# A change to a kernel

A Trainium2 kernel in raw Bass. Each change is traced through the code before it is run; then its result is given, and at the end why.

## The inputs

From the reference program:

~~~python
D_MODEL = 1024
BATCH = 1
SEQ = 256
DEPTH = 2
DEC_BATCH = 8
DEC_SEQ = 16
PAST_LEN = 256
CHUNK = 64
N_HEADS = 16
HEAD_DIM = D_MODEL // N_HEADS
D_FF = 2816
CONV_K = 31
N_A = DEPTH // 2
N_B = DEPTH - N_A
N_SUB = 3
ALPHA = float((2 * DEPTH) ** 0.25)
BETA = float((8 * DEPTH) ** -0.25)
Q_BLOCK = 128
LN_EPS = 1e-5
kernel_name = 'yoco_conformer_fox_stream_step'
_drawn_inputs = setup_inputs
def setup_inputs(seed: int = 0) -> dict:
    key = jax.random.key(seed)
    ks = jax.random.split(key, 40)
    n = lambda i, shape, s: jax.random.normal(ks[i], shape, jnp.float32) * s
    D = D_MODEL
    return {
        'x_prompt': n(0, (BATCH, SEQ, D), 1.0),
        'x_sample': n(1, (DEC_BATCH, DEC_SEQ, D), 1.0),
        'cache_conv': n(2, (N_A, DEC_BATCH, CONV_K - 1, D), 0.5),
        'cache_k': n(3, (DEC_BATCH, PAST_LEN, N_HEADS, HEAD_DIM), 1.0),
        'cache_v': n(4, (DEC_BATCH, PAST_LEN, N_HEADS, HEAD_DIM), BETA),
        'cache_logf': jax.nn.log_sigmoid(3.0 + n(5, (DEC_BATCH, PAST_LEN, N_HEADS), 1.0)),
        'c_prompt': n(6, (BATCH, D), 1.0),
        'c_sample': n(7, (DEC_BATCH, D), 1.0),
        'w_ada': n(8, (DEPTH, D, N_SUB * 3 * D), 0.1 * D ** -0.5),
        'b_ada': n(9, (DEPTH, N_SUB * 3 * D), 0.01),
        'ln_g': 1.0 + n(10, (DEPTH, N_SUB, D), 0.01),
        'ln_b': n(11, (DEPTH, N_SUB, D), 0.01),
        'ffn_w_gate': n(12, (DEPTH, 2, D, D_FF), D ** -0.5),
        'ffn_w_up': n(13, (DEPTH, 2, D, D_FF), D ** -0.5),
        'ffn_w_down': n(14, (DEPTH, 2, D_FF, D), BETA * D_FF ** -0.5),
        'pw1_w': n(15, (N_A, D, 2 * D), D ** -0.5),
        'pw1_b': n(16, (N_A, 2 * D), 0.01),
        'dw_w': n(17, (N_A, CONV_K, D), CONV_K ** -0.5),
        'dw_b': n(18, (N_A, D), 0.01),
        'conv_ln_g': 1.0 + n(19, (N_A, D), 0.01),
        'conv_ln_b': n(20, (N_A, D), 0.01),
        'pw2_w': n(21, (N_A, D, D), BETA * D ** -0.5),
        'pw2_b': n(22, (N_A, D), 0.01),
        'w_ada_kv': n(23, (D, 2 * D), 0.1 * D ** -0.5),
        'b_ada_kv': n(24, (2 * D,), 0.01),
        'w_k': n(25, (D, D), D ** -0.5),
        'w_v': n(26, (D, D), BETA * D ** -0.5),
        'w_f': n(27, (D, N_HEADS), D ** -0.5),
        'b_f': jnp.linspace(1.0, 6.0, N_HEADS, dtype=jnp.float32) + n(28, (N_HEADS,), 0.01),
        'w_q': n(29, (N_B, D, D), D ** -0.5),
        'w_o': n(30, (N_B, D, D), BETA * D ** -0.5),
    }
def setup_inputs(seed=0):
    import zlib
    import numpy as np
    out = dict(_drawn_inputs(seed))
    spreads = {}
    factors = {'cache_logf': 8.0,
     'b_ada': 3.721,
     'pw1_b': 5.351,
     'dw_b': 8.0,
     'conv_ln_g': 8.0,
     'conv_ln_b': 8.0,
     'pw2_b': 7.823,
     'b_ada_kv': 3.964}
    for name, (base, spread) in spreads.items():
        noise = np.random.default_rng([zlib.crc32(name.encode()), seed]).standard_normal(out[name].shape)
        drawn = base * np.exp(spread * noise) if base else spread * noise
        out[name] = __import__('jax').numpy.asarray(drawn.astype(out[name].dtype))
    for name, factor in factors.items():
        out[name] = (out[name] * factor).astype(out[name].dtype)
    return out
~~~

## The kernel

This version passes the check below. Parts that the changes do not touch are left out, as marked.

~~~python
from contextlib import ExitStack
import numpy as np
import concourse.bass as bass
from concourse import mybir
F32 = mybir.dt.float32
F32R = mybir.dt.float32r
ALU = mybir.AluOpType
ACT = mybir.ActivationFunctionType
AX = mybir.AxisListType
P = 128
D = 1024
KT = D // P
SEQ = 256
DB, DS = 8, 16
T = SEQ + DB * DS
FF = 2816
FT = FF // P
PAST = 256
# ... lines 19 to 25 stand in the diff
NG = 1 + DB
ALPHA = float(4 ** 0.25)
EPS = 1e-5
UNIT = 1024
RING = 4
NB32 = T // 32
DOWN_K = ((0, 8), (8, 7), (15, 7))
FFN_UNITS = 2 * FT + 3 * KT
# ... lines 34 to 51 left out
def _par(name, n):
    PAR[name] = (PAR["_end"][1], n)
    PAR["_end"] = (0, PAR["_end"][1] + n)
PAR["_end"] = (0, 0)
_par("ln_g", 7 * KT)
_par("ln_b", 7 * KT)
_par("cln_g", KT)
_par("cln_b", KT)
_par("b_ada", KT * N_VEC)
# ... lines 61 to 66 stand in the diff
C_ID, C_ONES, C_SELH, C_MP, C_MS, C_HEAD = 0, 128, 256, 512, 640, 656
N_CONST = 664
R_SELH, R_MP, R_MS, R_HEAD = (P + c - C_SELH for c in (C_SELH, C_MP, C_MS, C_HEAD))
N_ROUND = P + N_CONST - C_SELH
NCUM, NCS = DB * NK + SEQ, DB * NK
NCX = H * NCUM // P
JOBS = (("p", 0), ("p", 1), ("s", 0), ("p", 2), ("s", 1), ("p", 3), ("s", 2), ("p", 4), ("s", 3), ("p", 5), ("s", 4),
# ... lines 74 to 92 left out
def build_program(nc, W, ADA0, ADA, par_d, con_d, x_d, c_d, conv_d, cw_d, kt_d, v_d, lf_d, wf_d,
                  y_o, kT_o, v_o, lf_o, conv_o, nc_d):
    with ExitStack() as ctx:
        place = [(nc.sbuf_base + 31) // 32 * 32]
        def at(name, shape, offset, dt=F32):
            return nc.alloc_sbuf_tensor_at(name, shape, dt, offset=offset)
        def sb(name, shape, dt=F32):
            n = int(np.prod(shape[1:])) * 4
# ... lines 101 to 103 left out
        def sem(name):
            return ctx.enter_context(nc.semaphore(name))
        xa = sb("xa", [P, KT, T])
        z = sb("z", [P, KT, T])
        hH = sb("hH", [P, KT, T], F32R)
        hL = sb("hL", [P, KT, T], F32R)
        raw = sb("raw", [P, RING, UNIT])
        wH = sb("wH", [P, RING, UNIT], F32R)
        wL = sb("wL", [P, RING, UNIT], F32R)
        araw = sb("araw", [P, 2, 2, 512])
        hid = place[0]
        hidH = sb("hidH", [P, FT, T], F32R)
        hidL = sb("hidL", [P, FT, T], F32R)
        BLK = KT * T * 4
# ... lines 118 to 125 stand in the diff
        assert o4 + 4 * KT * DB * HIST <= hid + 3 * BLK and KT * HIST * NG <= 16 * UW
        assert o4 + 48 * UW <= hid + 2 * FT * T * 4
        kvH = at("kvH", [P, KT, T], hid, F32R)
        kvL = at("kvL", [P, KT, T], hid + BLK, F32R)
        kv32 = at("kv32", [P, KT, T], hid + 2 * BLK)
        kF = at("kF", [P, KT, T], hid + 3 * BLK)
        vS = at("vS", [P, 3, D], hid + 4 * BLK)
        hH_off = hH.manual_sbuf_range[0]
        lfA = at("lfA", [H, NCUM], hH_off)
        lfS = lfA[:, 0:DB * NK].rearrange("h (b n) -> h b n", b=DB)
        lfP = lfA[:, DB * NK:NCUM]
        hL_off = hL.manual_sbuf_range[0]
        piece_at = {"raw": araw, "H": at("gapH", [P, 3, 2, 512], hH_off), "L": at("gapL", [P, 3, 2, 512], hL_off),
                    "D": at("gapD", [P, 6, 2, 512], hid), "E": at("gapE", [P, 4, 2, 512], hid + 4 * BLK)}
# ... lines 140 to 144 left out
        q32 = at("q32", [P, KT, T], hid)
        KA = at("KA", [P, KT, SEQ], hid + 12288)
        VA = at("VA", [P, 2, D], hid + 20480)
        qP = at("qP", [P, 2, 2, SEQ], hid + 28672)
        Kn = at("Kn", [P, KT, DB * DS], araw.manual_sbuf_range[0])
        KTb = at("KTb", [P, 2, KT, PAST], hid + 32768)
        Vb = at("Vb", [P, 2, 2, D], hid + 49152)
# ... lines 152 to 155 left out
        con = sb("con", [P, C_SELH])
# ... lines 157 to 167 left out
        tmp = sb("tmp", [P, 2, T])
        epS = sb("epS", [P, 2, DB * DS])
        zs = sb("zs", [P, T])
        rstd = sb("rstd", [P, T])
        mS = sb("mS", [P, T])
        vC = sb("vC", [P, 3, NB32])
        cS = sb("cS", [P, T])
# ... lines 175 to 186 left out
        ncX, ncXL = at("ncX", [P, NCX], sqs.manual_sbuf_range[0]), at("ncXL", [P, NCX], rstd.manual_sbuf_range[0])
        ncXH = at("ncXH", [P, NCX], mS.manual_sbuf_range[0], F32R)
        conS = at("conS", [P, N_CONST - C_SELH], sqb.manual_sbuf_range[0])
# ... lines 190 to 192 left out
        prS = [at("prS0", [P, NK], sg_off), at("prS1", [P, 512], sg_off + 4 * NK), at("prS2", [P, NK], hid + 65536),
# ... lines 194 to 196 left out
        gap_c = [at(f"gapC{i}", [P, 2, 512], offset) for i, offset in enumerate(
            (o4 + 48 * UW, hid + 4 * KT * UW, o4, sg.manual_sbuf_range[0]))]
        assert o4 + 48 * UW + 4096 <= hid + 2 * FT * T * 4 and o4 + 4096 <= hid + 3 * BLK
        ident = con[:, C_ID:C_ID + P]
        ones = con[:, C_ONES:C_ONES + P]
        bank = [ctx.enter_context(nc.psum_tensor(f"bank{i}", [P, 512], F32)) for i in range(8)]
        MEAN, VAR, ADB = bank[6], bank[4], bank[7]
        def pcol(name, c=0, n=1):
            a = PAR[name][0]
            return par[:, bass.ds(a + c, n)]
        par_in, wf_in, con_in, x_in, c_in, convc_in, lf_in, conv_out = (sem(n) for n in (
            "par_in", "wf_in", "con_in", "x_in", "c_in", "convc_in", "lf_in", "conv_out"))
        land_in = [sem(f"land_in{i}") for i in range(FIRST_CHUNKS)]
        w_in = [sem(f"w_in{i}") for i in range(RING)]
        w_hi = sem("w_hi")
        w_lo = sem("w_lo")
        w_used = sem("w_used")
        piece_in = {p: sem(f"{p}_in") for p in ("raw0", "raw1", *GAP_B, *GAP_C, *GAP_E, *GAP_F, "H0", "H1", "D0", "D1")}
        a0_mm, a0_tv, a0_mod = (sem(n) for n in ("a0_mm", "a0_tv", "a0_mod"))
        a_mm, a_tv, a_mod = (sem(n) for n in ("a_mm", "a_tv", "a_mod"))
        cact_ok, init_dve, init_pool = sem("cact_ok"), sem("init_dve"), sem("init_pool")
        z_ready = sem("z_ready")
        c_mm, cs_done, xc_done, xcp_done, y0_done = (sem(n) for n in (
            "c_mm", "cs_done", "xc_done", "xcp_done", "y0_done"))
        sq_done, sqs_done, ys_done, mean_ok, var_ok = (sem(n) for n in (
            "sq_done", "sqs_done", "ys_done", "mean_ok", "var_ok"))
        ms_done, sd_done = sem("ms_done"), sem("sd_done")
        vr_done, rs_done, zc_done, zn_done = (sem(n) for n in (
            "vr_done", "rs_done", "zc_done", "zn_done"))
        mt_done, vt_done, m2_done, rc_done = (sem(n) for n in ("mt_done", "vt_done", "m2_done", "rc_done"))
        ab0_done, ab_done, hp_done, hs1_done, hs_done, hh_done, hl_done, xa_done = (sem(n) for n in (
            "ab0_done", "ab_done", "hp_done", "hs1_done", "hs_done", "hh_done", "hl_done", "xa_done"))
        sm_done = sem("sm_done")
        gm_done = sem("gm_done")
        ep1_done = sem("ep1_done")
        sg_done = [sem(f"sg_done{i}") for i in range(4)]
        prod = [sem(f"prod{i}") for i in range(4)]
        hidh = [sem(f"hidh{i}") for i in range(4)]
        hidl = [sem(f"hidl{i}") for i in range(4)]
        hist_ok, sig_done, u_done, cv_mm, convst_ok = (sem(n) for n in (
# ... lines 237 to 243 stand in the diff
        nch_done, ncl_done, conr_done, ncp_in, ncs_in, ncr_done, ncx_in, ncx_out = (sem(n) for n in (
            "nch_done", "ncl_done", "conr_done", "ncp_in", "ncs_in", "ncr_done", "ncx_in", "ncx_out"))
        q_done, qp_done, qbd_done, nc_zero = (sem(n) for n in ("q_done", "qp_done", "qbd_done", "nc_zero"))
        ka_in, va_in, kn_in = sem("ka_in"), sem("va_in"), sem("kn_in")
        sk_in, sv_in = ([sem(f"{n}{i}") for i in range(2)] for n in ("sk_in", "sv_in"))
        turn_mm, turned = sem("turn_mm"), sem("turned")
        s_mm, nm_done, p_done, ri_done, pn_done, t_mm, pt_done, pv_mm, pv_free = (sem(n) for n in (
            "s_mm", "nm_done", "p_done", "ri_done", "pn_done", "t_mm", "pt_done", "pv_mm", "pv_free"))
        y_done = sem("y_done")
# ... lines 253 to 255 left out
        M_S0, M_S1, M_PW2, M_S2, M_KV, M_S3, M_S4, M_O, M_S5 = range(9)
        FFN_M = [M_S0, M_S2, M_S3, M_S5]
# ... lines 258 to 263 left out
        def streams(ap):
            return ap.rearrange("p k (b t) -> p k b t", b=DB)
# ... lines 266 to 269 left out
        def window(ap, q):
            return (ap[:, q:q + SEQ],
                    ap[:, HIST + SEQ:UROW].rearrange("p (b t) -> p b t", b=DB)[:, :, q:q + DS])
        def over_tokens(ap, k):
            return ap.unsqueeze(3).to_broadcast([P, k, DB, DS])
# ... lines 275 to 282 left out
        def shifted_rows(queue, d, t):
            for g in range(4):
                queue.dma_start(u4[32 * t:32 * t + 32, d % 3, g, 0:UR], uF[32 * g:32 * g + 32, d, t:t + UR])\
# ... lines 286 to 288 left out
        def _(sp):
# ... lines 290 to 304 left out
            def ffn(fi):
# ... lines 306 to 331 left out
                for m in range(24):
# ... lines 333 to 336 left out
                    elif late == 0 and t == 2 * n_down:
# ... lines 338 to 341 left out
                    if 10 <= m < 12:
                        piece(gap[0], m - 8)
                    elif 12 <= m < 16:
                        piece(gap[1], m - 12)
                    w_unit(u + 48 + m, m % RING)
                sp.wait_ge(w_used, u + FFN_UNITS)
                for kq in range(4):
# ... lines 349 to 368 stand in the diff
                if d > 2:
                    sp.wait_ge(cv_mm, d - 2)
                for t in range(2):
                    shifted_rows(sp, d, t)
                if d > 1:
                    sp.wait_ge(cv_mm, d - 1)
                    load_taps(d)
# ... lines 376 to 379 left out
            for i in range(4):
# ... lines 381 to 387 left out
                elif i == 3:
# ... lines 389 to 451 left out
            for b in range(2, DB):
# ... lines 453 to 471 left out
        def _(pool):
            g = nc.gpsimd
            g.memset(qbd[:], 0.0).then_inc(init_pool, 1)
            def center(n, q):
                pool.wait_ge(cs_done, n + 1)
                if q == 2:
                    pool.wait_ge(xa_done, KT * (n + (n == 0)))
                if q == 0:
                    g.tensor_tensor(z[:, 0, :], z[:, 0, :], cS[:], ALU.subtract).then_inc(y0_done, 1)
                else:
                    ks = slice(2 * q, 2 * q + 2)
                    g.tensor_tensor(xa[:, ks, :], xa[:, ks, :], cS[:].unsqueeze(1).to_broadcast([P, 2, T]),
                                    ALU.subtract).then_inc(xcp_done, 1)
            def add_tile(n, k):
                pool.wait_ge(z_ready, 2 + KT * n + k + 1)
                if k == 2:
                    g.tensor_tensor(zs[:], z[:, 1, :], z[:, 2, :], ALU.add).then_inc(ys_done, 1)
                elif k > 2:
                    pool.wait_ge(ys_done, 5 * n + k - 2)
                    g.tensor_tensor(zs[:], zs[:], z[:, k, :], ALU.add).then_inc(ys_done, 1)
            def add_square(n, k):
                pool.wait_ge(sq_done, KT * n + k + 1)
                if k == 1:
                    g.tensor_tensor(sqs[:], sqb[:, 0], sqb[:, 1], ALU.add).then_inc(sqs_done, 1)
                else:
                    pool.wait_ge(sqs_done, 6 * n + k - 1)
                    g.tensor_tensor(sqs[:], sqs[:], sqb[:, k % 2], ALU.add).then_inc(sqs_done, 1)
# ... lines 499 to 504 left out
            def modulate(mi):
                n, _, _, kv = MODS[mi]
                dst = kv32 if mi in (3, 4) else h32
                if mi > 0:
                    pool.wait_ge(ab_done, mi)
                for k0, nk in PARTS:
# ... lines 511 to 518 left out
                    g.tensor_tensor(dd, streams(z[:, ks, SEQ:T]),
                                    over_tokens(Am[:, mi % 2, ks, 1:NG], nk), ALU.mult).then_inc(hs1_done, nk)
                    pool.wait_ge(hs1_done, KT * mi + k0 + nk)
                    g.tensor_tensor(dd, dd, over_tokens(Bm[:, mi % 2, ks, 1:NG], nk), ALU.add)\
                        .then_inc(hs_done, nk)
            def residual(e):
                for k in range(KT):
                    c = e * KT + k
                    g.tensor_scalar(xa[:, k, :], z[:, k, :], gA[:, c:c + 1], bA[:, c:c + 1],
                                    ALU.mult, ALU.add).then_inc(xa_done, 1)
# ... lines 529 to 534 left out
            g.memset(uF[:, :, 0:HIST], 0.0).then_inc(hist_ok, 1)
            g.memset(uF[:, :, UROW:UW], 0.0).then_inc(hist_ok, 1)
            for k in range(KT):
                op = g.tensor_copy(uF[:, k, HIST + SEQ:UROW].rearrange("p (b t) -> p b t", b=DB)[:, :, 0:HIST],
# ... lines 539 to 545 left out
            for k in range(KT):
                g.tensor_copy(conv_st[:, k, 0:HIST], uF[:, k, SEQ:SEQ + HIST])
                op = g.tensor_copy(conv_st[:, k, HIST:].rearrange("p (b t) -> p b t", b=DB),
                                   uF[:, k, HIST + SEQ:UROW].rearrange("p (b t) -> p b t", b=DB)[:, :, DS:DS + HIST])
# ... lines 550 to 591 left out
        def _(act):
# ... lines 593 to 600 left out
            def shift(n):
                act.wait_ge(c_mm, n + 1)
                a.activation(cS[:], MEAN[:, 0:T], ACT.Copy, scale=float(KT)).then_inc(cs_done, 1)
            def square(n, k):
                if k == 0:
                    act.wait_ge(y0_done, n + 1)
                else:
                    act.wait_ge(z_ready, 2 + KT * n + k + 1)
# ... lines 609 to 611 left out
            def mean_square(n, following=None):
                act.wait_ge(mean_ok, n + 1)
                a.activation(mS[:], MEAN[:, 0:T], ACT.Copy).then_inc(ms_done, 1)
# ... lines 615 to 618 left out
            def split_h(m, mi, src, dst):
                if mi:
                    act.wait_ge(ab_done, mi)
                if mi in (1, 5):
                    act.wait_ge(a_mm, last_in("H", FFN_GAP[mi // 2]))
                for k0, nk in PARTS:
                    if mi is not None:
                        if mi == 0:
                            act.wait_ge(x_in, 16)
                            act.wait_ge(ab0_done, k0 // 2 + 1)
                        elif mi != 4:
                            act.wait_ge(zn_done, KT * MODS[mi][0] + k0 + nk)
                        if mi != 4:
                            for k in range(k0, k0 + nk):
                                a.activation(src[:, k, 0:SEQ], z[:, k, 0:SEQ], ACT.Identity,
                                             bias=Bm[:, mi % 2, k, 0:1], scale=Am[:, mi % 2, k, 0:1])\
                                    .then_inc(hp_done, 1)
                        act.wait_ge(hp_done, KT * mi + k0 + nk)
                        act.wait_ge(hs_done, KT * mi + k0 + nk)
                    a.activation(dst[:, k0:k0 + nk, :], src[:, k0:k0 + nk, :], ACT.Copy).then_inc(hh_done, nk)
                    if mi == 0 and k0 == 1:
                        for n in range(RING):
                            refill(n, n, wait_used=False)
            def ffn(fi):
                u = FFN_U[fi]
                def gate_up(i):
                    for j in range(2):
# ... lines 646 to 652 left out
                        a.activation(hidH[:, f, :], tmp[:, j, :], ACT.Copy).then_inc(hidh[fi], 1)
# ... lines 654 to 657 left out
                for dd in range(KT):
# ... lines 659 to 663 left out
                            square(n_ln, dd - 1)
                    if dd == 0:
                        shift(n_ln)
                    elif dd == 1:
                        square(n_ln, 0)
                square(n_ln, KT - 1)
                mean_square(n_ln, (ACT.Sigmoid, None, None, None)[fi])
# ... lines 671 to 680 stand in the diff
            for d in range(KT):
                j, n = d % 2, U_PW1 + 2 * d
                if d == 3:
                    shift(1)
                act.wait_ge(w_used, n + 2)
                act.wait_ge(u_done, d + 1)
                a.activation(sg[:, j, :], bank[2 * j + 1][:, 0:T], ACT.Sigmoid,
                             bias=pcol("pw1_b", KT + d)).then_inc(sig_done, 1)
# ... lines 689 to 703 left out
            for k0, nk in PARTS:
                act.wait_ge(zn_done, KT * 1 + k0 + nk)
                for k in range(k0, k0 + nk):
                    a.activation(h32[:, k, :], z[:, k, :], ACT.Silu, bias=pcol("cln_b", k),
                                 scale=pcol("cln_g", k)).then_inc(silu_done, 1)
                act.wait_ge(silu_done, k0 + nk)
                a.activation(hH[:, k0:k0 + nk, :], h32[:, k0:k0 + nk, :], ACT.Copy).then_inc(hh_done, nk)
            def projected(u, n_ln):
                for d in range(KT):
                    refill(u + RING + d, d % RING)
                    if d == 0:
                        shift(n_ln)
# ... lines 716 to 721 left out
            split_h(M_S2, 2, h32, hH)
            act.wait_ge(conv_out, 16)
            ffn(1)
            split_h(M_KV, 3, kv32, kvH)
# ... lines 726 to 737 left out
            split_h(M_S3, 4, kv32, hH)
# ... lines 739 to 749 left out
            split_h(M_S4, 5, h32, hH)
# ... lines 751 to 789 left out
            act.wait_ge(turned, DB)
            for k0, nk in PARTS:
                if k0 == 4:
                    act.wait_ge(pv_free, NJ)
                a.activation(hH[:, k0:k0 + nk, :], z[:, k0:k0 + nk, :], ACT.Copy).then_inc(hh_done, nk)
            projected(U_O, 5)
            split_h(M_S5, 6, h32, hH)
            ffn(3)
            for k in range(KT):
                c = 6 * KT + k
                act.wait_ge(zn_done, KT * 6 + max(k + 1, 2 * (k // 2) + 2 if k > 1 else 0))
                op = a.activation(z[:, k, :], z[:, k, :], ACT.Identity, bias=pcol("ln_b", c), scale=pcol("ln_g", c))
# ... lines 802 to 804 left out
        def _(dve):
# ... lines 806 to 811 left out
            def refill(n, slot):
                dve.wait_ge(w_hi, n + 1)
                v.tensor_tensor(wL[:, slot, :], raw[:, slot, :], wH[:, slot, :].bitcast(F32), ALU.subtract)\
                    .then_inc(w_lo, 1)
            def modulation(s, bank=ADB):
# ... lines 817 to 821 left out
                v.tensor_tensor(mods[:, bass.ds(k, 4), :], adaT[:, :, 0:NG],
                                pcol("b_ada", k, 4).unsqueeze(2).to_broadcast([P, 4, NG]), ALU.add).then_inc(a_mod, 1)
            def first_modulation(p):
# ... lines 825 to 831 left out
                v.tensor_tensor(mods[:, k:k + 2, :], adaT[:, 0:2, 0:NG],
                                pcol("b_ada", k, 2).unsqueeze(2).to_broadcast([P, 2, NG]), ALU.add).then_inc(a0_mod, 1)
            def center(n, k0, nk):
                dve.wait_ge(cs_done, n + 1)
                v.tensor_tensor(xa[:, k0:k0 + nk, :], xa[:, k0:k0 + nk, :],
                                cS[:].unsqueeze(1).to_broadcast([P, nk, T]), ALU.subtract).then_inc(xc_done, 1)
            def normalise(n, h=None, gap=(), second=bank[5]):
                def mean_out(k0, nk):
                    ks = slice(k0, k0 + nk)
                    v.tensor_tensor(z[:, ks, :], z[:, ks, :],
                                    mS[:].unsqueeze(1).to_broadcast([P, nk, T]), ALU.subtract)\
                        .then_inc(zc_done, nk)
                def scaled(k0, nk):
                    ks = slice(k0, k0 + nk)
                    dve.wait_ge(zc_done, KT * n + k0 + nk)
                    v.tensor_tensor(z[:, ks, :], z[:, ks, :],
                                    rstd[:].unsqueeze(1).to_broadcast([P, nk, T]), ALU.mult).then_inc(zn_done, nk)
                dve.wait_ge(ms_done, n + 1)
                v.transpose(mT[:].rearrange("p b c -> p (b c)"), mS[:]).then_inc(mt_done, 1)
                dve.wait_ge(mt_done, n + 1)
                v.tensor_tensor(vC[:, 0], mT[:, :, 0], mT[:, :, 0], ALU.mult).then_inc(m2_done, 1)
# ... lines 853 to 856 left out
                v.tensor_tensor(vC[:, 1], vT[:, :, 0], vC[:, 0], ALU.subtract).then_inc(vr_done, 1)
# ... lines 858 to 861 left out
                v.transpose(rstd[:].rearrange("p (b c) -> p b c", c=32),
# ... lines 863 to 886 left out
            def prepare_first(pair):
# ... lines 888 to 891 left out
                shift, scale = mods[:, 2 * pair:2 * pair + 2, :], mods[:, KT + 2 * pair:KT + 2 * pair + 2, :]
                gg = pcol("ln_g", 2 * pair, 2).unsqueeze(2).to_broadcast([P, 2, NG])
                bb = pcol("ln_b", 2 * pair, 2).unsqueeze(2).to_broadcast([P, 2, NG])
                step(v.scalar_tensor_tensor(Am[:, 0, ks], scale, 1.0, gg, ALU.add, ALU.mult))
                step(v.scalar_tensor_tensor(Bm[:, 0, ks], scale, 1.0, bb, ALU.add, ALU.mult))
                v.tensor_tensor(Bm[:, 0, ks], Bm[:, 0, ks], shift, ALU.add).then_inc(ab0_done, 1)
            def prepare(mi):
                _, e, vec, _ = MODS[mi]
                dve.wait_ge(a_mod, 1 + 2 * (vec + 2) - FIRST_CHUNKS // 2)
                shift, scale = mods[:, KT * vec:KT * vec + KT, :], mods[:, KT * vec + KT:KT * vec + 2 * KT, :]
                gg = pcol("ln_g", e * KT, KT).unsqueeze(2).to_broadcast([P, KT, NG])
                bb = pcol("ln_b", e * KT, KT).unsqueeze(2).to_broadcast([P, KT, NG])
                step(v.scalar_tensor_tensor(Am[:, mi % 2], scale, 1.0, gg, ALU.add, ALU.mult))
                step(v.scalar_tensor_tensor(Bm[:, mi % 2], scale, 1.0, bb, ALU.add, ALU.mult))
                v.tensor_tensor(Bm[:, mi % 2], Bm[:, mi % 2], shift, ALU.add).then_inc(ab_done, 1)
            def modulate(mi):
                dve.wait_ge(ab_done, mi)
                for k in range(KT):
                    v.tensor_scalar(kv32[:, k, 0:SEQ], z[:, k, 0:SEQ], Am[:, mi % 2, k, 0:1],
                                    Bm[:, mi % 2, k, 0:1], ALU.mult, ALU.add).then_inc(hp_done, 1)
            def rest(m, src, hi, lo, k0, nk):
                ks = slice(k0, k0 + nk)
                dve.wait_ge(hh_done, KT * m + k0 + nk)
                v.tensor_tensor(lo[:, ks, :], src[:, ks, :], hi[:, ks, :].bitcast(F32), ALU.subtract)\
                    .then_inc(hl_done, nk)
            def rest_h(m, src, hi, lo):
                for k0, nk in PARTS:
                    rest(m, src, hi, lo, k0, nk)
            def gate(r):
                vec = GATE_VEC[r]
                dve.wait_ge(a_mod, 1 + 2 * (vec + 1) - FIRST_CHUNKS // 2)
                v.tensor_scalar(Gm[:, r % 2], mods[:, KT * vec:KT * vec + KT, :], 1.0,
                                1.0 if r in (1, 4) else 0.5, ALU.add, ALU.mult).then_inc(gm_done, 1)
                dve.wait_ge(gm_done, r + 1)
            def add_residual(r, d, src, par2, bias=None):
# ... lines 927 to 929 left out
                elif d >= 4:
                    dve.wait_ge(xcp_done, 2 * r + d // 2 - 1)
                if bias is None:
                    v.scalar_tensor_tensor(z[:, d, 0:SEQ], src[:, 0:SEQ], G[:, d, 0:1], xa[:, d, 0:SEQ],
                                           ALU.mult, ALU.add)
                    v.tensor_tensor(epS[:, par2].rearrange("p (b t) -> p b t", b=DB),
                                    src[:, SEQ:T].rearrange("p (b t) -> p b t", b=DB),
                                    G[:, d, 1:NG].unsqueeze(2).to_broadcast([P, DB, DS]), ALU.mult)\
                        .then_inc(ep1_done, 1)
                else:
                    v.tensor_scalar(z[:, d, 0:SEQ], src[:, 0:SEQ], bias, G[:, d, 0:1], ALU.add, ALU.mult)
                    v.scalar_tensor_tensor(epS[:, par2].rearrange("p (b t) -> p b t", b=DB),
                                           src[:, SEQ:T].rearrange("p (b t) -> p b t", b=DB), bias,
                                           G[:, d, 1:NG].unsqueeze(2).to_broadcast([P, DB, DS]),
                                           ALU.add, ALU.mult).then_inc(ep1_done, 1)
                dve.wait_ge(ep1_done, KT * r + d + 1)
                if bias is not None:
                    v.tensor_tensor(z[:, d, 0:SEQ], z[:, d, 0:SEQ], xa[:, d, 0:SEQ], ALU.add)
                v.tensor_tensor(z[:, d, SEQ:T], epS[:, par2], xa[:, d, SEQ:T], ALU.add).then_inc(z_ready, 1)
            def ffn(fi):
                u, (s, n_up, n_down) = FFN_U[fi], FFN_ADA[fi]
                r, n_ln = FFN_SUB[fi], FFN_LN[fi]
                def gate_up(i):
                    for j in range(2):
# ... lines 954 to 956 left out
                        v.tensor_tensor(tmp[:, j, :], sg[:, j, :], bank[2 * j + 1][:, 0:T], ALU.mult)\
# ... lines 958 to 961 left out
                        v.tensor_tensor(hidL[:, f, :], tmp[:, j, :], hidH[:, f, :].bitcast(F32), ALU.subtract)\
# ... lines 963 to 994 left out
            NEXT_H = {0: (M_S1, h32, hH, hL), 1: (M_S2, h32, hH, hL), 2: (M_KV, kv32, kvH, kvL),
                      3: (M_S4, h32, hH, hL), 4: (M_S5, h32, hH, hL), 5: None}
# ... lines 997 to 999 left out
            dve.sem_inc(z_ready, 2)
# ... lines 1001 to 1006 left out
            v.tensor_scalar(gA[:], par[:, g0:g0 + 7 * KT], ALPHA, None, ALU.mult)
            v.tensor_scalar(bA[:], par[:, b0:b0 + 7 * KT], ALPHA, None, ALU.mult).then_inc(init_dve, 1)
            for pair in range(KT // 2):
                prepare_first(pair)
                for k0, nk in PARTS:
                    if k0 // 2 == pair:
                        rest(M_S0, h32, hH, hL, k0, nk)
                if pair == 0:
                    for n in range(RING):
# ... lines 1016 to 1030 stand in the diff
                A = bank[2 * j]
                uP, uS = window(uF[:, d], HIST)
                v.scalar_tensor_tensor(uP, A[:, 0:SEQ], pcol("pw1_b", d), sg[:, j, 0:SEQ], ALU.add, ALU.mult)
                v.scalar_tensor_tensor(uS, A[:, SEQ:T].rearrange("p (b t) -> p b t", b=DB),
                                       pcol("pw1_b", d), sg[:, j, SEQ:T].rearrange("p (b t) -> p b t", b=DB),
                                       ALU.add, ALU.mult).then_inc(u_done, 1)
                refill(n + RING, 2 * j)
                refill(n + RING + 1, 2 * j + 1)
# ... lines 1039 to 1043 left out
            normalise(1, (M_PW2, h32, hH, hL), B_CONV_GAP, bank[3])
            def projected(u, r, n_ln, with_bias, gap):
                gate(r)
                dve.wait_ge(xa_done, KT * (r + 1))
                for d in range(KT):
# ... lines 1049 to 1054 left out
                    add_residual(r, d, bank[d % RING], d % 2, bias=pcol("pw2_b", d) if with_bias else None)
# ... lines 1056 to 1064 left out
            step(v.tensor_scalar(lf_l[:], bank[6][0:H, 0:T], par[0:H, PAR["b_f"][0]:PAR["b_f"][0] + 1], None,
                                 ALU.add))
            step(v.tensor_scalar(lf_m[:], lf_l[:], 0.0, None, ALU.min))
            v.scalar_tensor_tensor(lf_e[:], lf_m[:], -2.0, lf_l[:], ALU.mult, ALU.add).then_inc(lf_chain, 1)
            dve.wait_ge(lfg_done, 1)
            step(v.tensor_tensor(lf_n[:], lf_m[:], lf_g[:], ALU.subtract))
# ... lines 1071 to 1073 left out
            step(v.tensor_copy(lfS[:, :, PAST:NK], lf_n[:, SEQ:T].rearrange("h (b t) -> h b t", b=DB)))
            one_row = pcol("ln_g", 0)[0:H, :]
            for b in range(DB):
                v.tensor_tensor_scan(lfS[:, b], one_row.to_broadcast([H, NK]), lfS[:, b], 0.0,
                                     ALU.mult, ALU.subtract).then_inc(ncum_done, 1)
            v.tensor_tensor_scan(lfP, one_row.to_broadcast([H, SEQ]), lf_n[:, 0:SEQ], 0.0,
                                 ALU.mult, ALU.subtract).then_inc(ncum_done, 1)
            modulate(4)
            dve.wait_ge(lfo_done, 16)
            rest_h(M_S3, kv32, hH, hL)
# ... lines 1084 to 1086 left out
            v.tensor_tensor(ncXL[:], ncX[:], ncXH[:].bitcast(F32), ALU.subtract).then_inc(ncl_done, 1)
# ... lines 1088 to 1099 left out
            def norm(n):
                kind, _ = JOBS[n]
                for half in range(2):
# ... lines 1103 to 1106 left out
                    if kind == "p":
                        pr = prS[b][:, 0:2 * w].rearrange("p (h w) -> p h w", h=2)
                        v.tensor_tensor(pr, pr, rin[:, b, :].unsqueeze(2).to_broadcast([P, 2, w]), ALU.mult)\
                            .then_inc(pn_done, 1)
                    else:
                        v.tensor_scalar(prS[b][:, 0:w], prS[b][:, 0:w], rin[:, b, 0:1], None, ALU.mult)\
# ... lines 1113 to 1122 left out
            def out_stream(n):
                _, b = JOBS[n]
                dve.wait_ge(turn_mm, b + 1)
                for hh in range(2):
                    rows = slice(HD * hh, HD * hh + HD)
                    src = bank[7][rows, 0:2 * P].rearrange("p (k c) -> p k c", k=KT)
                    op = v.tensor_copy(z[rows, :, SEQ + DS * b:SEQ + DS * b + DS], src[:, :, DS * hh:DS * hh + DS])
# ... lines 1130 to 1146 left out
            rest_h(M_O, z, hH, hL)
# ... lines 1148 to 1150 left out
        def _(pe):
# ... lines 1152 to 1163 left out
            def lead(n0, movH, movL, ready, before={}):
                def three(j, k):
                    for q, (w, m) in enumerate(((wH, movH), (wH, movL), (wL, movH))):
                        op = mm(bank[j][:, 0:T], tile_w(w, j, k), m[:, k, :],
                                start=k == 0 and q == 0, stop=k == KT - 1 and q == 2)
                    return op
                for k in range(KT - 2):
                    if k in before:
                        before[k]()
                    if k < 2:
                        pe.wait_ge(hl_done, KT * ready + k + 1)
                    elif k % 2 == 0:
                        pe.wait_ge(hl_done, KT * ready + k + 2)
                    for j in range(RING):
                        if k == 0:
                            pe.wait_ge(w_lo, n0 + j + 1)
                        three(j, k)
                pe.wait_ge(hl_done, KT * ready + KT)
                for j in range(RING):
                    three(j, KT - 2)
                    three(j, KT - 1).then_inc(w_used, 1)
# ... lines 1185 to 1203 left out
            def gap_block(n, s, place, second=bank[5]):
                out = (ADB, second, MEAN)[place]
                if place == 0:
                    pe.wait_ge(a_tv, s + 1)
                elif place == 2:
                    pe.wait_ge(ms_done, n + 1)
                for kq, where in enumerate(PLACES[s]):
# ... lines 1211 to 1216 stand in the diff
                pe.wait_ge(ys_done, 5 * (n + 1))
                mm(MEAN[:, 0:T], ones, zs[:], start=True, stop=False)
                pe.wait_ge(sqs_done, 6 * (n + 1))
                mm(VAR[:, 0:T], ones, sqs[:], start=True, stop=False)
                pe.wait_ge(z_ready, 2 + KT * (n + 1))
                mm(MEAN[:, 0:T], ones, z[:, KT - 1, :], start=False, stop=True).then_inc(mean_ok, 1)
                pe.wait_ge(sq_done, KT * (n + 1))
# ... lines 1224 to 1226 left out
            def ffn(fi):
                u, (s, n_up, n_down) = FFN_U[fi], FFN_ADA[fi]
                m = FFN_M[fi]
                def gate_up(i, block=None, half=0):
                    for j in range(2):
                        f, n = 2 * i + j, u + 4 * i + 2 * j
                        pe.wait_ge(prod[fi], f + 1)
                        unit(n, 2 * j, bank[2 * j][:, 0:T], hH, hL)
                        unit(n + 1, 2 * j + 1, bank[2 * j + 1][:, 0:T], hH, hL)
# ... lines 1236 to 1242 stand in the diff
                        gate_up(2 * i + 1, s + i, 0)
                        gate_up(2 * i + 2, s + i, 1)
                if n_up < 5:
                    with pe.Fori(2 * n_up + 1, 11) as i:
                        gate_up(i)
                for dd in range(KT):
                    pe.wait_ge(z_ready, KT * FFN_LN[fi] + dd + 1)
                    for j, (k0, nk) in enumerate(DOWN_K):
                        n = u + 2 * FT + 3 * dd + j
                        pe.wait_ge(hidl[fi], k0 + nk)
                        unit(n, (3 * dd + j) % RING, bank[4 + dd % 2][:, 0:T], hidH, hidL, k0, nk,
                             start=j == 0, stop=j == 2)
                        if j == 2 and dd < 2 * n_down:
                            for half in range(2):
                                body_piece(s + n_up + dd // 2, 2 * (dd % 2) + half)
# ... lines 1258 to 1264 stand in the diff
                    c = FIRST[p]
                    if p > 1:
                        pe.wait_ge(a0_tv, p - 1)
                    pe.wait_ge(land_in[c], 32)
# ... lines 1269 to 1277 stand in the diff
                pe.wait_ge(taps_in[s], 16 * (d // 2) + 16)
                pe.wait_ge(u4_in[d % 3], 256 * (d // 3) + 256)
                pe.wait_ge(z_ready, 2 + KT + d - 1)
                for part in range(2):
                    for q in range(QUADS):
                        for g in range(4):
                            rows = slice(32 * g, 32 * g + 32)
                            src = window(u4[:, d % 3, g], 4 * q)[part]
                            acc = out[rows, 0:SEQ] if part == 0 else \
                                out[rows, SEQ:T].rearrange("p (b t) -> p b t", b=DB)
                            op = mm(acc, taps4[:, s, q, rows], src, start=q == 0, stop=q == QUADS - 1)
                op.then_inc(cv_mm, 1)
            for d in range(KT):
                j, n = d % 2, U_PW1 + 2 * d
                if d == 0:
                    lead(U_PW1, hH, hL, M_S1)
                elif d > 1:
                    pe.wait_ge(u_done, d + 1)
                    unit(n, 2 * j, bank[2 * j][:, 0:T], hH, hL)
                    if d == 3:
                        shift(1)
                    unit(n + 1, 2 * j + 1, bank[2 * j + 1][:, 0:T], hH, hL)
# ... lines 1300 to 1302 left out
                if d > 1:
                    taps(d - 2)
            taps(KT - 2)
            taps(KT - 1)
# ... lines 1307 to 1309 left out
            def projected(u, n_ln, m, gap):
                for d in range(KT):
                    if d >= RING:
                        pe.wait_ge(z_ready, 2 + KT * n_ln + d - RING + 1)
                    unit(u + d, d % RING, bank[d % RING][:, 0:T], hH, hL, ready=m if d == 0 else None)
                    if d == 1:
                        shift(n_ln)
# ... lines 1317 to 1319 left out
            lead(U_K, kvH, kvL, M_KV)
# ... lines 1321 to 1345 left out
            lead(U_Q, hH, hL, M_S4)
# ... lines 1347 to 1431 left out
            def query(k):
                if k > RING + 1:
                    pe.wait_ge(q_done, k - 1)
                unit(U_Q + k, k % RING, bank[7 - k % 2][:, 0:T], hH, hL)
# ... lines 1436 to 1454 left out
def _cols(a):
    return np.ascontiguousarray(a.reshape(-1, P).T)
def _weight_stream(i):
    W = np.zeros((N_UNITS, P, UNIT), np.float32)
# ... lines 1459 to 1471 left out
    ffn(U_FFN1, 0, 1)
    square(U_K, i["w_k"])
    W[U_V:U_V + KT] = i["w_v"].reshape(4, 2, P, 2, 512).transpose(3, 0, 2, 1, 4).reshape(KT, P, UNIT)
    ffn(U_FFN2, 1, 0)
    square(U_Q, i["w_q"][0])
    square(U_O, i["w_o"][0])
    ffn(U_FFN3, 1, 1)
# ... lines 1479 to 1485 stand in the diff
    return cw.reshape(KT, P, QUADS * P)
def _constants():
    con = np.zeros((P, N_CONST), np.float32)
    r = np.arange(P)
    con[:, C_ID:C_ID + P] = np.eye(P)
    con[:, C_ONES:C_ONES + P] = 1.0 / D
    con[np.arange(H), C_HEAD + np.arange(H) % KT] = 1.0
    for hf in range(2):
        con[8 * hf + r // DS, C_SELH + P * hf + r] = 1.0
        con[H + 8 * hf + r // DS, C_SELH + P * hf + r] = 1.0
    con[:, C_MP:C_MP + P] = np.where(r[None, :] <= r[:, None], 0.0, NEG)
    con[:, C_MS:C_MS + DS] = np.where(np.arange(DS)[None, :] <= (r % DS)[:, None], 0.0, NEG)
    return con
def kernel(**inputs):
    import concourse.bacc as bacc
    from concourse.bass_utils import run_bass_kernel_spmd as run
    i = {k: np.asarray(v) for k, v in inputs.items()}
    par = np.zeros((P, N_PAR), np.float32)
    def put(name, a):
        a0, n = PAR[name]
        par[:, a0:a0 + n] = a
    one = np.ones((P, KT), np.float32)
    put("ln_g", np.concatenate([one, _cols(i["ln_g"])], 1))
    put("ln_b", np.concatenate([0 * one, _cols(i["ln_b"])], 1))
    put("cln_g", _cols(i["conv_ln_g"]))
    put("cln_b", _cols(i["conv_ln_b"]))
    put("b_ada", np.concatenate([_cols(i["b_ada"][0]), _cols(i["b_ada_kv"]), _cols(i["b_ada"][1])], 1))
# ... lines 1513 to 1518 stand in the diff
    ada0 = ada[:, 0:n0].reshape(2, 4, P, FIRST_CHUNKS, 2, 4, 32).transpose(3, 0, 2, 1, 5, 4, 6)
    ada1 = ada[:, n0:].reshape(4, 2, P, BLOCKS, 4, 4, 32).transpose(3, 0, 2, 1, 5, 4, 6)
    x = np.concatenate([i["x_prompt"].reshape(SEQ, D), i["x_sample"].reshape(DB * DS, D)], 0)
    c = np.zeros((32, D), np.float32)
    c[0:1], c[1:NG] = i["c_prompt"], i["c_sample"]
    def fm(a):
        return np.ascontiguousarray(a.reshape(-1, KT, P).transpose(2, 1, 0))
    arrays = {
        "W": _weight_stream(i), "ADA0": np.ascontiguousarray(ada0.reshape(2 * FIRST_CHUNKS, P, 4, 256)),
        "ADA": np.ascontiguousarray(ada1.reshape(4 * BLOCKS, P, 2, 512)), "par_d": par, "con_d": _constants(),
        "x_d": fm(x), "c_d": fm(c),
        "conv_d": fm(i["cache_conv"][0].reshape(DB * HIST, D)).reshape(P, KT, DB, HIST),
        "cw_d": _tap_blocks(i["dw_w"][0]),
        "kt_d": np.ascontiguousarray(
            i["cache_k"].reshape(DB, PAST, KT, P).transpose(0, 3, 2, 1)),
        "v_d": i["cache_v"].reshape(DB, PAST, D),
        "lf_d": np.ascontiguousarray(i["cache_logf"].transpose(2, 0, 1)),
        "wf_d": np.ascontiguousarray(i["w_f"].reshape(KT, P, H).transpose(1, 0, 2)),
# ... lines 1537 to 1544 left out
    def rows(a):
        return np.asarray(a).transpose(2, 1, 0).reshape(-1, D)
    y, k, v, lf, cv = rows(r["y_o"]), rows(r["kT_o"]), r["v_o"], r["lf_o"].T, rows(r["conv_o"])
    return (y[:SEQ].reshape(1, SEQ, D), y[SEQ:].reshape(DB, DS, D),
            cv[:HIST].reshape(1, 1, HIST, D),
            k[:SEQ].reshape(1, SEQ, H, HD), v[:SEQ].reshape(1, SEQ, H, HD), lf[:SEQ].reshape(1, SEQ, H),
            cv[HIST:].reshape(1, DB, HIST, D),
            k[SEQ:].reshape(DB, DS, H, HD), v[SEQ:].reshape(DB, DS, H, HD), lf[SEQ:].reshape(DB, DS, H))
~~~

## The check

Each version is built for the chip and then run in the instruction-level simulator with its race detector on. The run must end, and the outputs must be finite and agree with the reference within bounds. A version can fail by a data race, a semaphore race, a deadlock, NaN or inf, wrong values, a read of memory that it has not written, or a refusal by the build. The simulator fills memory that was never written with NaN and refuses most reads of bytes that still belong to an earlier tile. The race detector takes semaphore waits and drains, with what follows from them, as order. Queue order serves between TensorE's matmuls and transposes, except in the row-tile case below; on another engine it does not order a compute instruction's write after an earlier compute instruction's read, whatever the distance. It also counts as data races, when nothing orders them, two engines on one PSUM bank and 32-partition quadrant, reads included; two matmuls from different row tiles of one tiling mode into one bank and quadrant; and two Pool instructions in which different Q7 cores both read or both write the same 16 partitions, the cores being counted from each operand's start partition. A wait on an engine's compute instruction covers its earlier compute instructions. Most reads of SBUF or PSUM bytes last written under another tensor's name are refused, padding included.

## Change 1, to the kernel above

~~~diff
--- before.py
+++ after.py
@@ -19,7 +19,8 @@
 H, HD = 16, 64
 CK = 31
 HIST = CK - 1
-QUADS = (CK + 3) // 4
+QUADS = CK // 4
+REST = CK - 4 * QUADS
 UROW = HIST + SEQ + DB * (HIST + DS)
 UW = UROW + 2
 UR = UROW - 2
@@ -61,6 +62,7 @@
 _par("pw1_b", 2 * KT)
 _par("pw2_b", KT)
 _par("dw_b", KT)
+_par("dw_rest", REST * KT)
 _par("b_f", 1)
 N_PAR = PAR["_end"][1]
 PARTS = ((0, 1), (1, 1), (2, 2), (4, 2), (6, 2))
@@ -118,8 +120,8 @@
         land = at("land", [P, FIRST_CHUNKS, 2, 4, 256], hid)
         h32 = at("h32", [P, KT, T], hid + 3 * BLK)
         uF = at("uF", [P, KT, UW], hid)
-        taps4 = at("taps4", [P, 2, QUADS, P], hid + 4 * KT * UW)
-        o4 = hid + 4 * KT * UW + 8 * QUADS * P
+        taps4 = at("taps4", [P, 2, QUADS + 1, P], hid + 4 * KT * UW)
+        o4 = hid + 4 * KT * UW + 8 * (QUADS + 1) * P
         conv_in = at("conv_in", [P, KT, DB, HIST], o4)
         u4 = at("u4", [P, 3, 4, UW], o4)
         conv_st = at("conv_st", [P, KT, HIST * NG], o4 + 32 * UW)
@@ -237,7 +239,7 @@
             "hist_ok", "sig_done", "u_done", "cv_mm", "convst_ok"))
         taps_in = [sem(f"taps_in{i}") for i in range(2)]
         u4_in = [sem(f"u4_in{i}") for i in range(3)]
-        silu_done = sem("silu_done")
+        silu_done, rest_done = sem("silu_done"), sem("rest_done")
         kf_done, vs_done, f_mm, lf_chain, lfe_done, lfg_done, ncum_done, lfo_done = (sem(n) for n in (
             "kf_done", "vs_done", "f_mm", "lf_chain", "lfe_done", "lfg_done", "ncum_done", "lfo_done"))
         kv_out, nc_out, fin_out = sem("kv_out"), sem("nc_out"), sem("fin_out")
@@ -349,20 +351,20 @@
                     piece(gap[2], kq)
             sp.dma_start(craw[:], c_d).then_inc(c_in, 16)
             sp.dma_start(par[:], par_d).then_inc(par_in, 16)
-            sp.dma_start(con[:], con_d[:, 0:C_SELH]).then_inc(con_in, 16)
-            sp.dma_start(conS[:], con_d[:, C_SELH:N_CONST]).then_inc(con_in, 16)
             for p, c in enumerate(FIRST):
                 for j in range(2):
                     sp.dma_start(land[:, c, j], ADA0[2 * c + j]).then_inc(land_in[c], 16)
                 if p == 1:
                     sp.dma_start(z[:], x_d).then_inc(x_in, 16)
                     w_units(U_FFN0, RING, wait=False)
+            sp.dma_start(con[:], con_d[:, 0:C_SELH]).then_inc(con_in, 16)
+            sp.dma_start(conS[:], con_d[:, C_SELH:N_CONST]).then_inc(con_in, 16)
             ffn(0)
             sp.dma_start(wf[:], wf_d).then_inc(wf_in, 16)
             sp.wait_ge(mean_ok, 1)
             sp.dma_start(conv_in[:], conv_d).then_inc(convc_in, 16)
             def load_taps(d):
-                sp.dma_start(taps4[:, d % 2], cw_d[d].rearrange("p (q c) -> p q c", q=QUADS))\
+                sp.dma_start(taps4[:, d % 2, 0:QUADS], cw_d[d].rearrange("p (q c) -> p q c", q=QUADS))\
                     .then_inc(taps_in[d % 2], 16)
             def conv_tile(d):
                 sp.wait_ge(u_done, 2 + d + 1)
@@ -671,10 +673,10 @@
             act.wait_ge(c_in, 16)
             a.activation(cact[:], craw[:], ACT.Silu).then_inc(cact_ok, 1)
             act.wait_ge(par_in, 16)
+            split_h(M_S0, 0, h32, hH)
             act.wait_ge(con_in, 32)
             a.activation(conR[:, 0:P], ident, ACT.Copy)
             a.activation(conR[:, P:N_ROUND], conS[:], ACT.Copy).then_inc(conr_done, 1)
-            split_h(M_S0, 0, h32, hH)
             ffn(0)
             split_h(M_S1, 1, h32, hH)
             act.wait_ge(hl_done, 8 * M_S1 + 8)
@@ -1016,15 +1018,33 @@
                         refill(n, n)
             ffn(0)
             dve.wait_ge(hist_ok, 3)
+            def rest_taps(d):
+                total = tmp[:, d % 2]
+                acc = (total[:, 0:SEQ], total[:, SEQ:T].rearrange("p (b t) -> p b t", b=DB))
+                shift = (cS[:, 0:SEQ], cS[:, SEQ:T].rearrange("p (b t) -> p b t", b=DB))
+                if d > 0:
+                    dve.wait_ge(cs_done, 2)
+                if d > 1:
+                    dve.wait_ge(z_ready, 2 + KT + d - 1)
+                for q in range(REST):
+                    w = pcol("dw_rest", KT * q + d)
+                    for part in range(2):
+                        src = window(uF[:, d], 4 * QUADS + q)[part]
+                        if q == 0 and d == 0:
+                            op = v.tensor_scalar(acc[part], src, w, None, ALU.mult)
+                        elif q == 0:
+                            op = v.scalar_tensor_tensor(acc[part], src, w, shift[part], ALU.mult, ALU.subtract)
+                        else:
+                            dve.wait_ge(rest_done, 2 * REST * d + 2 * q + part - 1)
+                            op = v.scalar_tensor_tensor(acc[part], src, w, acc[part], ALU.mult, ALU.add)
+                        op.then_inc(rest_done, 1)
             def conv_out_tile(d):
+                rest_taps(d)
                 dve.wait_ge(cv_mm, d + 1)
                 dve.wait_ge(xa_done, KT + d + 1)
-                acc, b = bank[4 + d % 2][:, 0:T], pcol("dw_b", d)
-                if d == 0:
-                    v.tensor_scalar(z[:, d, :], acc, b, None, ALU.add).then_inc(z_ready, 1)
-                else:
-                    dve.wait_ge(cs_done, 2)
-                    v.scalar_tensor_tensor(z[:, d, :], acc, b, cS[:], ALU.add, ALU.subtract).then_inc(z_ready, 1)
+                dve.wait_ge(rest_done, 2 * REST * (d + 1))
+                v.scalar_tensor_tensor(z[:, d, :], bank[4 + d % 2][:, 0:T], pcol("dw_b", d), tmp[:, d % 2],
+                                       ALU.add, ALU.add).then_inc(z_ready, 1)
             for d in range(KT):
                 j, n = d % 2, U_PW1 + 2 * d
                 dve.wait_ge(sig_done, d + 1)
@@ -1211,6 +1231,8 @@
                     pe.wait_ge(piece_in[where], 16 * PIECE_USES[4 * s + kq][0] + 16)
                     ada_piece(kq, piece_tile(where), out)
             def shift(n):
+                if n == 0:
+                    pe.wait_ge(con_in, 32)
                 pe.wait_ge(z_ready, 2 + KT * n + 1)
                 mm(MEAN[:, 0:T], ones, z[:, 0, :], start=True, stop=True).then_inc(c_mm, 1)
             def stats(n, gap=(), second=bank[5]):
@@ -1236,7 +1258,7 @@
                     if block is not None:
                         for j in range(2):
                             loop_piece(block, s, 2 * half + j)
-                lead(u, hH, hL, m, {0: first_two_pairs, 2: lambda: first_pair(2),
+                lead(u, hH, hL, m, {0: lambda: first_pair(0), 2: middle_pairs,
                                     4: lambda: first_pair(3)} if fi == 0 else {})
                 if n_up:
                     with pe.Fori(0, n_up) as i:
@@ -1258,7 +1280,6 @@
                         if j == 0 and dd == 1:
                             shift(FFN_LN[fi])
                 stats(FFN_LN[fi], FFN_GAP[fi])
-            pe.wait_ge(con_in, 32)
             pe.wait_ge(cact_ok, 1)
             def first_pair(pair):
                 for p in (2 * pair, 2 * pair + 1):
@@ -1269,9 +1290,9 @@
                     for k in range(KT):
                         op = four_blocks((ADB, MEAN)[p % 2], 64, land[:, c, k // 4, k % 4], k, k == 0, k == KT - 1)
                     op.then_inc(a0_mm, 1)
-            def first_two_pairs():
-                first_pair(0)
+            def middle_pairs():
                 first_pair(1)
+                first_pair(2)
             ffn(0)
             def taps(d):
                 s, out = d % 2, bank[4 + d % 2]
@@ -1479,7 +1500,7 @@
     return W
 def _tap_blocks(w):
     taps = np.zeros((4 * QUADS, D), np.float32)
-    taps[:CK] = w
+    taps[:] = w[:4 * QUADS]
     cw = np.zeros((KT, 4, 32, QUADS, 4, 32), np.float32)
     c = np.arange(32)
     cw[:, :, c, :, :, c] = taps.reshape(QUADS, 4, KT, 4, 32).transpose(4, 2, 1, 0, 3)
@@ -1513,6 +1534,7 @@
     put("pw1_b", _cols(i["pw1_b"]))
     put("pw2_b", _cols(i["pw2_b"]))
     put("dw_b", _cols(i["dw_b"]))
+    put("dw_rest", np.concatenate([_cols(i["dw_w"][0][4 * QUADS + q]) for q in range(REST)], 1))
     par[0:H, PAR["b_f"][0]] = i["b_f"]
     ada = np.concatenate([i["w_ada"][0], i["w_ada_kv"], i["w_ada"][1]], 1)
     n0 = 256 * FIRST_CHUNKS
~~~

### Trace

1. Hunks in order.
   - Constants: QUADS goes 8→7, with REST = 3.
   - `par` gains 24 columns, `dw_rest`.
   - `taps4` and `o4` use QUADS+1.
   - A new semaphore `rest_done` appears.
   - SP: the `con`/`conS` loads move behind the `land`, x and first weight loads. `load_taps` fills 7 of 8 slots.
   - ACT: `split_h(M_S0…)` now precedes the `con_in` wait and the `conR` copies.
   - DVE: `rest_taps` computes taps 28 to 30 into `tmp`. `conv_out_tile` adds `tmp` in place of `cS`.
   - PE: the `con_in` wait moves into `shift(0)`. The first-modulation pairs regroup to 0 | 1,2 | 3.
   - Host: tap blocks have 28 rows, and `dw_rest` is filled.

2. Layout. 7+1 = 8 slots, so `o4` stays hid + 20992 + 8192 and the asserts on it keep their values. PE reads `taps4[:, s, q, rows]` for q = 0..6, exactly what `taps4[:, d % 2, 0:QUADS]` loads, so the eighth slot is never read. `par` grows by 96 bytes per partition. The total cannot be formed, because several allocations are left out.

3. Host tap indices. `taps[:] = w[:28]` has shape (28, D), and `reshape(QUADS, 4, KT, 4, 32)` matches it. u4 row group t is uF shifted by t, so block q holds tap 4q+t, for taps 0..27. The rest uses `window(uF[:, d], 28+q)` with column `KT*q + d`. `put` concatenates three [P, 8] blocks, so column 8q+d is tap 28+q of channel tile d. Every tap is counted once. The PSUM group closes at `q == QUADS - 1`, which is 6.

4. Windows. For q = 30 the prompt part is columns 30..285, and the sample part is 30..45 of 46. Both are inside data written by DVE or, for the halo, by Pool under `dve.wait_ge(hist_ok, 3)`.

5. Does `rest_taps(d)` read uF before DVE's own write of it has landed? It now stands before the `cv_mm` wait, and the Trainium skill's VectorE page warns that the drain does not make a same-engine read-after-write safe. SP waits `u_done` at 2+d+1 for tile d, so the count starts at 2. ACT waits `u_done, d+1` before `sig_done` of iteration d, meaning tile d-2 is written. DVE opens iteration d with `dve.wait_ge(sig_done, d + 1)`. The calls of `conv_out_tile` are left out. PE runs `taps(d - 2)` in iteration d, so tile 0 cannot be finished earlier than iteration 2. At iteration 2, sig_done 3 implies u_done 3, covering tile 0. At iteration 3, sig_done 4 covers tile 1.

6. The tail, tiles 6 and 7, has no later `sig_done`. `rest_taps(6)` waits z_ready 2+8+5 = 15. The count before conv is 10 and tile j makes it 11+j, so 15 is tile 4's final instruction. That tile cannot be done before iteration 6, and if it follows the uF write there, the wait also covers u tile 6. `rest_taps(7)` waits 16, tile 5, in iteration 7 behind u tile 7. A wait on an engine's compute instruction covers its earlier compute instructions, so the gap closes unless the unseen calls stand ahead of the uF writes. The printed order puts those writes at the head of the loop body.

7. The `rest_done` chain. Each d adds 6.
   - d=0: q=1 part 0 waits 1, part 1 waits 2; q=2 waits 3 and 4; the final wait is 6.
   - d=3: q=1 waits 19 and 20, the final wait 24.
   - d=7: q=2 waits 45 and 46, the final wait 48.
   Each wait names the preceding write of the same part, and only DVE increments.

8. Reuse of `tmp`. Tile d overwrites half d%2, last read by tile d-2's z write. `z_ready, 2 + KT + d - 1` is 11 at d=2 (tile 0 done) and 16 at d=7 (tile 5 done). For d = 0 and 1 the previous users are in ffn(0): ACT's copy to `hidH`, whose result DVE's subtract reads, and that subtract itself. PE waits `hidl` for all 22 tiles before finishing the down units that DVE's residuals consume, and DVE waits its own later `ep1_done`. Both readers are therefore past.

9. Is `cS` current? For d=0 it is not used, as before. For d>0 `cs_done, 2` is waited. PE's `shift(1)` at d==3 needs z_ready 11, given by tile 0 in iteration 2, and ACT runs shift(1) before sig_done 4. There is no cycle. The value is src·w − cS, then two added taps, then bank + dw_b + tmp, which equals the old z.

10. Operands. `scalar_tensor_tensor` has uF and `tmp` or `cS`, all from partition 0; the z write has one PSUM tensor plus an SBUF one. This respects the limit of one PSUM tensor input for VectorE. The bank read still follows `cv_mm, d+1`, and the z write still follows `xa_done`. The Q7 rule is untouched.

11. Late `con`. The first printed PE use of `ones` is `shift(0)`, which now waits 32; `stats` follows it. The printed first modulation reads `land`, without the identity. `conS` lies on `sqb`. Might ACT's square overwrite it while ACT still reads it for `conR`? square(0,0) waits y0_done, Pool waits cs_done first, and cs_done is an ACT instruction after the `conR` copies. That orders read before write. Where `conR` lies, and its readers, are left out; `conr_done` still follows both copies.

12. Pair regrouping. At k=0 PE runs pair 0, then needs hl_done 1 and w_lo; at k=1 hl_done 2. ACT needs ab0_done 1 for both tiles, and its refills come after k0==1. DVE refills inside pair 0. At k=2 PE runs pairs 1 and 2: p=4 waits a0_tv 3, which DVE gives after p=2. Then hl_done 4 needs only pair 1. At k=4 pair 3 runs and hl_done 6 needs pair 2; the final 8 needs pair 3. DVE's pair 1 waits only for PE work whose inputs came from pair 0. The loop is free of a cycle, if `prepare_first`, partly left out, handles its own pair only.

13. SP now issues con after z and the weights, with `wait=False`, and nothing ahead of it needs con. No deadlock.

14. Weighing. No printed line leads to a fault. The riskiest new access is DVE's uF read for tiles 6 and 7, closed by `dve.wait_ge(z_ready, 2 + KT + d - 1)`; the residual risk is in unseen call placement and SBUF space. The forecast is a pass.

Verdict before the run: it passes the check (chance of passing: 83 in 100).

### Result

The version failed with a data race.

~~~text
RaceCondition: Single-core race (core 0)
WRITE(gapC3_134) without proper synchronization with prior op READ(tmp_103) which is DVE instruction #302, but this WRITE is only synchronized with DVE instructions through #286. The current op is SDMA packets on HWDGE queue of SP (qSPDynamicHW) engines 0,1,2,3,4,5,6,7,8,9,10,11,12,13,14,15 (#234 on engine 0).
Prior Instruction I-3940 : DVE TensorScalarPtr wait:S[rest_done]>=42 out=[dt.float32@z_50_set+2304:[[3072, 128], [1, 384]]] in=[dt.float32@bank4_set:[[512, 128], [1, 384]], dt.float32@par_90_set+318:[[345, 128], [1, 1]], dt.float32@tmp_103_set:[[768, 128], [1, 384]]] op0=AluOpType.add reverse0=False op1=AluOpType.add reverse1=False apply_transpose=False is_tensor_scalar_addr=False is_scalar_tensor_tensor=True is_tensor_tensor_scan=False negate_second_output=False  update:S[z_ready]++1
Current Instruction I-505 :  SP DMACopy out=[dt.float32@gapC3_134_set:[[1024, 128], [1, 1024]]] in=[dt.float32@ADA_set+6684672:[[1024, 128], [1, 1024]]] queue=qSPDynamicHW mode=Copy oob_is_err=True cce_op=AluOpType.bypass single_packet=False ant_dge_precooked=True  update:S[C3_in]+=16
~~~

## Trying a fix

The current op is SP's load of `gapC3`. The prior op is DVE #302: `rest_done` 42 = 6·7 and z offset 2304 = 6·384 make it tile 6's z write, reading `tmp` half 0. `gapC3` is 4096 bytes from the start of `sg`, whose two halves of T floats take 3072, so it reaches at most 1024 bytes into `tmp`. SP is ordered only through DVE #286, likely iteration 7's u write. The change line `total = tmp[:, d % 2]` put conv-time data there. A repair must keep that read outside the load's bytes or order the load after it. Half 1 starts at byte 1536, beyond reach, and needs no unseen SP line. With one half for all tiles, each first write must wait for the preceding tile's z write. No other printed place uses `tmp` during the convolution.

~~~diff
--- before.py
+++ after.py
@@ -1020,11 +1020,10 @@
             dve.wait_ge(hist_ok, 3)
             def rest_taps(d):
-                total = tmp[:, d % 2]
+                total = tmp[:, 1]
                 acc = (total[:, 0:SEQ], total[:, SEQ:T].rearrange("p (b t) -> p b t", b=DB))
                 shift = (cS[:, 0:SEQ], cS[:, SEQ:T].rearrange("p (b t) -> p b t", b=DB))
                 if d > 0:
                     dve.wait_ge(cs_done, 2)
-                if d > 1:
-                    dve.wait_ge(z_ready, 2 + KT + d - 1)
+                    dve.wait_ge(z_ready, 2 + KT + d)
                 for q in range(REST):
                     w = pcol("dw_rest", KT * q + d)
@@ -1044,5 +1043,5 @@
                 dve.wait_ge(xa_done, KT + d + 1)
                 dve.wait_ge(rest_done, 2 * REST * (d + 1))
-                v.scalar_tensor_tensor(z[:, d, :], bank[4 + d % 2][:, 0:T], pcol("dw_b", d), tmp[:, d % 2],
+                v.scalar_tensor_tensor(z[:, d, :], bank[4 + d % 2][:, 0:T], pcol("dw_b", d), tmp[:, 1],
                                        ALU.add, ALU.add).then_inc(z_ready, 1)
             for d in range(KT):
~~~

All rest sums now lie past the last byte of `gapC3`. Tile d-1 brings `z_ready` to 10+d, exactly `2 + KT + d`, so its read precedes tile d's overwrite; DVE issued that tile earlier, so no cycle arises. Counts of `rest_done` and all space totals stay. The wait also covers later uF writes than before. The remaining risk is another overlay hidden by this first error, such as an unseen early load over uF. Chance of passing: 84 in 100.

The patched version passed the check.

The pass confirms that half 1 of `tmp` is clear of the load and that the new waits close no cycle; it was not run on a chip. The patch cures the fault. It gives up the two alternating halves: from tile 1 on, each tile's sums wait for the preceding tile's z write. That #286 is iteration 7's u write remains a guess at left-out lines. The printed asserts still do not bound `gapC3`'s reach past `sg`. The line that declares `sg` is left out, so its size and its place just before `tmp` are inferred; the message itself shows only that the load overlaps the bytes read from half 0.

## Why change 1 failed

The deciding rule is the checker's: semaphore waits and drains, with what follows from them, give order, and none of them put SP's load after the even tiles' last read of `tmp`.

Before the change no wait was needed there, because the printed convolution code left `tmp` idle. Whatever released `sg` to the load was then enough for the bytes past it as well.

A chip is exposed too (not run): the Trainium skill's SBUF page gives DMA its own ports, and its overview page lets engines synchronise only through semaphores, so ADA weights could replace the sums.

The trace in hindsight. Step 8 was incomplete, though what it states holds. It asked whether earlier users of `tmp` in ffn(0) were past and closed with "Both readers are therefore past". It never asked who else may write those bytes while they are newly live.

The place no step visited is `gap_c`, whose fourth offset is `sg.manual_sbuf_range[0]`. Comparing the size of its `[P, 2, 512]` tiles with that of `sg` shows the spill, and `tmp = sb("tmp", [P, 2, T])` was the obvious neighbour to test. No added line makes SP wait for the new reads.

Step 14 ranked the uF read as the riskiest access; the new life of `tmp` was riskier. Its "No printed line leads to a fault" was false as well, since the printed `gap_c` line reaches past `sg`. The recounts in steps 3, 6, 7 and 9 hold. The patched version keeps the counts of step 7 and changes only the half and the `z_ready` wait, which tile 1 now has too.

To carry over. When a change gives an idle scratch buffer a new live range, list every overlay whose byte extent reaches it, including one placed at a neighbour's start and longer than that neighbour. Then check that each write through the overlay is ordered after the new last read, or that its data is used up before the new first write.
